# A change to a kernel

A Trainium2 kernel in Tile. Each change is traced through the code before it is run; then its result is given, and at the end why.

## The inputs

From the reference program:

~~~python
D_MODEL = 2048
BATCH = 1
SEQ = 256
DEPTH = 1
N_Q_HEADS = 16
N_KV_HEADS = 4
Q_GROUP = N_Q_HEADS // N_KV_HEADS
HEAD_DIM = 128
WINDOW = 128
BLOCK = 128
ATTN_WIDTH = N_Q_HEADS * HEAD_DIM
KV_WIDTH = N_KV_HEADS * HEAD_DIM
SSM_WIDTH = D_MODEL // 2
SSM_GROUP = 16
SSM_GROUPS = SSM_WIDTH // SSM_GROUP
SSM_STATE = 64
DT_MIN = 1e-3
DT_MAX = 1e-1
PEER_HEADS = 8
N_KEYS = 128
N_EXPERTS = N_KEYS * N_KEYS
PEER_QDIM = 256
PEER_HALF = PEER_QDIM // 2
PEER_TOPK = 16
PEER_TOKEN_BLOCK = 128
RMS_EPS = 1e-6
IN_WIDTH = ATTN_WIDTH + 2 * KV_WIDTH + SSM_WIDTH + 2 * D_MODEL
IN_SPLITS = (ATTN_WIDTH, ATTN_WIDTH + KV_WIDTH, ATTN_WIDTH + 2 * KV_WIDTH,
             ATTN_WIDTH + 2 * KV_WIDTH + SSM_WIDTH,
             ATTN_WIDTH + 2 * KV_WIDTH + SSM_WIDTH + D_MODEL)
DEPTH_2 = 2
N_MIXERS = 2
N_LAYERS_A = (DEPTH_2 + 1) // 2
N_LAYERS_B = DEPTH_2 // 2
DSA_PATTERNS = ((128, 1), (512, 4), (2048, 16))
DSA_GROUPS = len(DSA_PATTERNS)
DSA_HEADS = 16
DSA_HEAD_DIM = 128
def setup_inputs(seed=0):
    out = dict(first_inputs(seed))
    for name, value in second_inputs(seed + 1).items():
        if name != "x":
            out[name + "_2"] = value
    return out
def setup_inputs(seed=0):
    import zlib
    import numpy as np
    out = dict(_drawn_inputs(seed))
    spreads = {}
    factors = {'mix_norm_g': 4.53,
     'q_norm_g': 8.0,
     'k_norm_g': 8.0,
     'attn_sink': 5.259,
     'ssm_a_re': 8.0,
     'ssm_b_re': 3.217,
     'ssm_b_im': 3.179,
     'ssm_c_re': 3.21,
     'ssm_c_im': 3.207,
     'ffn_norm_g': 3.057,
     'mla_q_norm_2': 8.0,
     'mla_kv_norm_2': 8.0,
     'ln_g_2': 3.99,
     'ln_b_2': 3.876}
    for name, (base, spread) in spreads.items():
        noise = np.random.default_rng([zlib.crc32(name.encode()), seed]).standard_normal(out[name].shape)
        drawn = base * np.exp(spread * noise) if base else spread * noise
        out[name] = __import__('jax').numpy.asarray(drawn.astype(out[name].dtype))
    for name, factor in factors.items():
        out[name] = (out[name] * factor).astype(out[name].dtype)
    return out
~~~

## The kernel

This version passes the check below. Parts that the changes do not touch are left out, as marked.

~~~python
import math
from contextlib import ExitStack, contextmanager
import numpy as np
import concourse.bass as bass
import concourse.tile as tile
from concourse import mybir
from concourse.masks import make_identity
F32 = mybir.dt.float32
BF16 = mybir.dt.bfloat16
F32R = mybir.dt.float32r
I32 = mybir.dt.int32
U32 = mybir.dt.uint32
# ... lines 13 to 17 left out
P = 128
S = 256
D = 2048
NT = 2
KB = D // P
HEADS = 16
MAGIC = 12582912.0
NEG = 1.0e30
AHEAD = 3000
# ... lines 27 to 33 stand in the diff
    a = np.float32(v)
    c1 = (a.view(np.uint32) & np.uint32(0xFFFFF000)).view(np.float32)
    b = np.float32(v - float(c1))
    c2 = (b.view(np.uint32) & np.uint32(0xFFFFF000)).view(np.float32)
    c3 = np.float32(v - float(c1) - float(c2))
    return float(c1), float(c2), float(c3)
class ActT:
    def __init__(self, hi, lo, per=8):
        self.h, self.l, self.per = hi, lo, per
# ... lines 43 to 46 left out
    def fetch(self, n):
        while self.coming and self.done < n:
            if next(self.coming, self) is self:
                self.coming = None
            self.done += 2
    def hi(self, kb):
        return self.h[kb // self.per][:, kb % self.per, :]
    def lo(self, kb):
        return self.l[kb // self.per][:, kb % self.per, :]
def later(gen, n):
    for _ in range(n):
        yield
    yield from gen
class Lane:
    def __init__(self, rate):
        self.rate, self.credit, self.work = rate, 0.0, []
    def add(self, gen):
        self.work.append(gen)
# ... lines 65 to 76 left out
    def drain(self, left=0):
        while len(self.work) > left:
            self.step()
class Kernel:
    def __init__(self, ctx, tc, a, out):
        self.tc, self.nc, self.a, self.out = tc, tc.nc, a, out
        ep = lambda **k: ctx.enter_context(tc.tile_pool(**k))
        self.cp = ep(name="const", bufs=1)
        self.up = ep(name="units", bufs=15)
        self.wp = ep(name="wts", bufs=3)
        self.tp = ep(name="tmp", bufs=2)
        self.pa = ep(name="acc", bufs=4, space=PSUM)
        self.px = ep(name="aux", bufs=4, space=PSUM)
        self.dp = ep(name="scratch", bufs=1, space=DRAM)
        self.lanes, self.pool_lo = [], False
        self.consts()
    def lane(self, rate):
        q = Lane(rate)
        self.lanes.append(q)
        return q
# ... lines 97 to 99 left out
    def u8(self, name, shape=(P, 2048), dt=F32):
        return self.up.tile(list(shape), dt, tag="u8", name=name)
    def t4(self, name, shape=(P, 1024), dt=F32):
        return self.tp.tile(list(shape), dt, tag="t4", name=name, bufs=4)
    def t2(self, name, shape=(P, 512), dt=F32):
        return self.tp.tile(list(shape), dt, tag="t2", name=name, bufs=7)
    def t1(self, name, shape=(P, 256), dt=F32):
        return self.tp.tile(list(shape), dt, tag="t1", name=name, bufs=8)
    def t0(self, name, shape=(P, 64), dt=F32):
        return self.tp.tile(list(shape), dt, tag="t0", name=name, bufs=12)
    def tiny(self, name, shape):
        return self.tp.tile(list(shape), F32, tag="tiny", name=name, bufs=8)
    def acc(self, name="acc"):
        return self.pa.tile([P, 512], F32, tag="acc", name=name)
    def aux(self, name="aux"):
        return self.px.tile([P, 512], F32, tag="aux", name=name)
    @contextmanager
    def phase(self, name):
        with self.tc.tile_pool(name=name, bufs=1, reuse_waits="tile") as p:
            keep, self.cp = self.cp, p
            yield
            self.cp = keep
    def consts(self):
        nc, cp = self.nc, self.cp
        self.ident = cp.tile([P, P], F32, name="ident")
        make_identity(nc, self.ident)
        self.half_pi = cp.tile([P, 1], F32, name="half_pi")
# ... lines 127 to 131 left out
        with self.tc.high_priority(offset=AHEAD):
            self.nc.sync.dma_start(out=out, in_=in_)
    def copy(self, out, in_):
        self.nc.scalar.activation(out, in_, AF.Copy)
    def rsqrt(self, var, n, eps):
# ... lines 137 to 146 left out
        for k in range(3):
            src = i.bitcast(F32) if k == 0 else r
            nc.vector.scalar_tensor_tensor(q, src, -0.5, src, ALU.mult, ALU.mult)
            nc.vector.tensor_tensor(q, q, v, ALU.mult)
            nc.vector.scalar_tensor_tensor(r, q, 1.5, src, ALU.add, ALU.mult)
# ... lines 152 to 154 left out
        for tt in range(NT):
# ... lines 156 to 163 left out
    def row_stats(self, name):
        return [self.t0(name, (P, 4, 6)) for _ in range(NT)]
    def act_t(self, nk, name):
        nt = -(-nk // 8)
        k = min(nk, 8)
        hi = [self.u8(f"{name}_h{i}", (P, k, S), F32R) for i in range(nt)]
        lo = [self.u8(f"{name}_l{i}", (P, k, S), F32R) for i in range(nt)]
        return ActT(hi, lo)
    def transpose_in(self, dst, src, kbs, scale=None):
        nc = self.nc
        for k0 in kbs[::2]:
            ps = self.aux("tr")
            for j in range(2):
                for tt in range(NT):
                    o = (j * NT + tt) * P
                    nc.tensor.transpose(ps[:, o:o + P], src(tt, k0 + j), self.ident)
            if scale is None:
                pv = ps.rearrange("p (k t) -> p k t", k=2)
                i, r = divmod(k0, dst.per)
                h = dst.h[i][:, r:r + 2, :]
                self.copy(h, pv)
                nc.vector.tensor_tensor(dst.l[i][:, r:r + 2, :], pv, h.bitcast(F32), ALU.subtract)
            else:
                for j in range(2):
                    pj = ps[:, j * S:(j + 1) * S]
                    g = scale[:, k0 + j:k0 + j + 1]
                    h = dst.hi(k0 + j)
                    nc.scalar.activation(h, pj, AF.Copy, scale=g)
                    nc.vector.scalar_tensor_tensor(dst.lo(k0 + j), pj, g, h.bitcast(F32),
                                                   ALU.mult, ALU.subtract)
            yield
    def columns(self, vec, n, name, fold=False):
        nc = self.nc
        rows = self.t2(name + "_r", (n, P))
        if fold:
            self.load(rows.rearrange("k (a i) -> k a i", a=4), vec.rearrange("(a k i) -> k a i", a=4, i=32))
        else:
            self.load(rows, vec.rearrange("(k p) -> k p", p=P))
        ps = self.aux("col")
        nc.tensor.transpose(ps[:, :n], rows, self.ident[:n, :n])
# ... lines 204 to 210 stand in the diff
            if fold:
                for k in range(nk):
                    nc.sync.dma_start(out=raw[:, k], in_=w.rearrange("(a k i) n -> a k i n", a=4, i=32)[
                        :, k0 + k, :, c0:c0 + n])
            else:
                nc.sync.dma_start(out=raw, in_=w[k0 * P:(k0 + nk) * P, c0:c0 + n].rearrange(
# ... lines 217 to 245 stand in the diff
        c1, c2, c3 = _split3(k / (2.0 * math.pi))
        hr = self.t0("tn_h", (P, n), F32R)
        nc.vector.tensor_copy(hr, th)
        h = hr.bitcast(F32)
        l = self.t0("tn_l", (P, n))
        nc.vector.tensor_tensor(l, th, h, ALU.subtract)
        p = self.t0("tn_p", (P, n))
        nc.vector.tensor_scalar(p, h, c1, None, ALU.mult)
        q = self.t0("tn_q", (P, n))
        nc.vector.tensor_scalar(q, p, MAGIC, MAGIC, ALU.add, ALU.subtract)
        nc.vector.tensor_tensor(p, p, q, ALU.subtract)
# ... lines 257 to 262 left out
    def wrap(self, f, tmp):
        nc = self.nc
        nc.vector.tensor_scalar(tmp, f, MAGIC, MAGIC, ALU.add, ALU.subtract)
        nc.vector.tensor_tensor(f, f, tmp, ALU.subtract)
# ... lines 267 to 271 left out
    def exp_small(self, out, x, n):
# ... lines 273 to 277 left out
        nc.vector.tensor_scalar(k, k, MAGIC, None, ALU.subtract)
# ... lines 279 to 299 left out
    def rms_t(self, xs, st, g, name, ahead=0, fold=False):
        nc = self.nc
        h = self.act_t(KB, name)
        def make():
            with self.tc.high_priority(offset=ahead):
                r = self.rms(st)
            for c in range(4):
                xn = []
                with self.tc.high_priority(offset=ahead):
                    for tt in range(NT):
                        t = self.t2(f"{name}_n")
                        tv, xv = t, xs[tt][:, c * 512:(c + 1) * 512]
                        if fold:
# ... lines 313 to 315 left out
                        xn.append(t)
                steps = self.transpose_in(h, lambda tt, kb: xn[tt][:, (kb % 4) * P:(kb % 4 + 1) * P],
                                          range(4 * c, 4 * c + 4), g)
                for _ in range(2):
                    with self.tc.high_priority(offset=ahead):
                        next(steps)
# ... lines 322 to 348 left out
    def ssm_params(self):
        nc, a = self.nc, self.a
        N = 64
        slots = self.u8("sp", (P, 32, N))
# ... lines 353 to 361 left out
        ps = self.aux("sp")
# ... lines 363 to 421 left out
        for k in ("b_re", "b_im", "c_re", "c_im"):
            raw = self.u8("raw_" + k, (N, 2048))
# ... lines 424 to 435 left out
        for k in ("b_re", "b_im", "c_re", "c_im"):
            v = raws[k]
            if k[2] == "r":
                pair = self.u8("par_" + k[0], (P, 2, N, 16))
            dst = pair[:, 0 if k[2] == "r" else 1]
# ... lines 441 to 449 left out
    def ssm_tables(self):
# ... lines 451 to 456 left out
        for q0 in range(0, 64, 8):
# ... lines 458 to 465 left out
            sc = self.t4("ph_sc", (P, 8, 2, 64))
# ... lines 467 to 518 left out
    def ssm_states(self, fb, d, wT, sc):
# ... lines 520 to 557 left out
        lo = 0 if d else 1
# ... lines 559 to 581 left out
        self.CX, self.S = [], []
# ... lines 583 to 592 left out
        for k0 in range(0, 8, 2):
# ... lines 594 to 608 left out
    def ssm_run(self):
        nc, uT = self.nc, self.uT
        q3 = (P, 4, 2, 64)
        for fb in range(8):
# ... lines 613 to 618 left out
            kT = []
# ... lines 620 to 638 left out
            for d in range(2):
                sc = self.t2("ph", q3)
# ... lines 641 to 672 left out
        for tt in range(NT):
# ... lines 674 to 678 left out
        for tt in range(NT):
# ... lines 680 to 683 left out
    def heads_t(self, src, out, scale=None):
        nc = self.nc
        for h0 in range(0, 4, 2):
            ps = self.aux("htr")
            for j in range(2):
                for tt in range(NT):
                    o = (j * NT + tt) * P
                    nc.tensor.transpose(ps[:, o:o + P], src(tt, h0 + j), self.ident)
            pv = ps.rearrange("p (h t) -> p h t", h=2)
            if scale is None:
                self.copy(out[:, h0:h0 + 2, :], pv)
            else:
                nc.scalar.activation(out[:, h0:h0 + 2, :], pv, AF.Copy, scale=scale)
            yield
# ... lines 698 to 707 left out
    def block1_consts(self):
        nc, a, cp = self.nc, self.a, self.cp
# ... lines 710 to 721 left out
    def attention1(self, g, q, kT, v, o):
        nc = self.nc
        qT = self.t4("qT", (P, 4, S))
# ... lines 725 to 727 left out
        for tt in range(NT):
# ... lines 729 to 755 left out
        for tt, (s, inv) in enumerate(rows):
# ... lines 757 to 769 left out
    def block1(self):
# ... lines 771 to 774 left out
        hT = self.rms_t(xs, st, g, "hT", 2 * AHEAD)
# ... lines 776 to 779 left out
        att = self.lane(1.0)
        ssm.add(self.ssm_params())
        ssm.add(self.ssm_tables())
        self.pool_lo = True
# ... lines 784 to 790 left out
        kv = self.u8("kv", (P, 2, 4, S))
        kT, v = kv[:, 0], kv[:, 1].rearrange("p a b -> p (a b)").rearrange("p (t c) -> p t c", t=2)
        ps = self.dense(hT, KB, w, 2048, 512)
        k = self.head_rms(ps, "k")
        att.add(later(self.heads_t(lambda tt, h: k[:, tt, h * P:(h + 1) * P], kT, self.gk), 2))
        ps = self.dense(hT, KB, w, 2560, 512)
        for tt in range(NT):
# ... lines 798 to 800 left out
        def gate(i, c):
            ps = self.dense(hT, KB, w, 4096 + 2048 * i + c * 512, 512)
            t = self.t4("gate", (P, 2, 512))
            for tt in range(NT):
                self.copy(t[:, tt], ps[tt])
            nc.sync.dma_start(out=gates[i, :, c], in_=t)
        def gate_in(i, c):
            t = self.t4("gate_in", (P, 2, 512))
# ... lines 809 to 811 left out
        self.pool_lo = False
        ssm.drain()
# ... lines 814 to 817 left out
        for c in range(8):
            if c < 4:
                if c % 2 == 0:
                    ou = self.u8(f"o{c}", (P, 2, 2, 512))
                ps = self.dense(hT, KB, w, c * 512, 512)
                os_.append(ou[:, c % 2])
                att.add(self.attention1(c, self.head_rms(ps, "q"), kT, v, os_[c]))
            else:
                gate(1, c - 4)
        att.drain()
        for c in range(4):
            gate(0, c)
        ssm.drain()
# ... lines 831 to 833 left out
        for c in range(4):
# ... lines 835 to 838 left out
            pa = self.dense(yT, 8, a["glu_w_a"][0], c * 512, 512)
            pb = self.dense(yT, 8, a["glu_w_b"][0], c * 512, 512)
            for tt in range(NT):
                sb = self.t2("glu_b")
# ... lines 843 to 845 left out
            merged.append(m)
        oT = self.act_t(KB, "oT")
        oT.come(self.transpose_in(oT, lambda tt, kb: os_[kb // 4][:, tt, (kb % 4) * P:(kb % 4 + 1) * P], range(KB)))
        for c in range(4):
            gt = gate_in(0, c)
            ps = self.dense(oT, KB, a["w_attn_o"][0], c * 512, 512)
            for tt in range(NT):
                t = self.t2("ya")
                nc.vector.tensor_tensor(t, ps[tt], gt[:, tt], ALU.mult)
                nc.vector.tensor_tensor(merged[c][:, tt], merged[c][:, tt], t, ALU.add)
        mT = self.act_t(KB, "mT")
        mT.come(self.transpose_in(mT, lambda tt, kb: merged[kb // 4][:, tt, (kb % 4) * P:(kb % 4 + 1) * P],
                                  range(KB)))
        xs = self.load_x()
        return xs, self.add_out(mT, a["w_out"][0], xs)
    def top16(self, v, idx, s, n, name):
        nc = self.nc
        r = self.t1(name + "_rest", (P, n))
# ... lines 864 to 868 left out
    def peer_keys(self):
        nc, a = self.nc, self.a
        kT = self.u8("keysT", (P, 4, 512))
        for c in range(4):
            keys = self.t2("keys", (P, 2, 2, P))
            for f in range(2):
                self.load(keys[:, :, f, :], a[f"peer_sub_keys_{f + 1}"][0, 2 * c:2 * c + 2].rearrange("h k d -> k h d"))
            kp = self.aux("keysT")
            for h in range(2):
                for f in range(2):
                    nc.tensor.transpose(kp[:, (2 * h + f) * P:(2 * h + f + 1) * P], keys[:, h, f, :], self.ident)
            self.copy(kT[:, c], kp)
# ... lines 881 to 895 stand in the diff
            for j in range(4):
                nc.tensor.matmul(sp[:, j * P:(j + 1) * P], lhsT=qT[:, j, tt * P:(tt + 1) * P],
                                 rhs=kT[:, j * P:(j + 1) * P], start=True, stop=True)
            sc = self.t2("psc_s")
            self.copy(sc, sp)
            for h in range(2):
                v = self.t0("pv", (P, 2, 16))
                ix = self.t0("pix", (P, 2, 16), U32)
                for f in range(2):
                    self.top16(v[:, f], ix[:, f], sc[:, (2 * h + f) * P:(2 * h + f + 1) * P], P, "k")
                hh = 2 * c + h
                nc.vector.tensor_copy(R["keys"][:, tt, :, hh, :], ix)
                cand = self.t1("cand", (P, 16, 16))
                nc.vector.tensor_tensor(cand, v[:, 0, :, None].to_broadcast([P, 16, 16]),
                                        v[:, 1, None, :].to_broadcast([P, 16, 16]), ALU.add)
                self.top16(R["top"][:, tt, hh, :], R["pos"][:, tt, hh, :], cand.rearrange("p a b -> p (a b)"), 256, "c")
            yield
    def peer_select(self):
        nc, R = self.nc, self.route
        top = R["top"].rearrange("p t h k -> p (t h) k")
        e = self.t1("gate_e", (P, 16, 16))
        nc.vector.tensor_tensor(e, top, top[:, :, 0:1].to_broadcast([P, 16, 16]), ALU.subtract)
# ... lines 918 to 921 left out
        nc.vector.tensor_tensor(e, e, den[:, :, None].to_broadcast([P, 16, 16]), ALU.mult)
        pos = R["pos"].rearrange("p t h k -> p (t h k)")
        cols = [None, None, e.rearrange("p a b -> p (a b)")]
        for f in range(2):
            b = self.t1("pos_b", (P, 256), U32)
# ... lines 927 to 930 left out
            bf = self.t1("pos_f", (P, 2, 8, 16))
            nc.vector.tensor_copy(bf.rearrange("p t h k -> p (t h k)"), b)
            sel = self.t1(f"sel{f}", (P, 2, P))
            for tt in range(NT):
                eq = self.u8("pick_eq", (P, 8, 16, 16))
                nc.vector.tensor_tensor(eq, bf[:, tt, :, :, None].to_broadcast([P, 8, 16, 16]),
                                        self.ramp128[:, None, None, 0:16].to_broadcast([P, 8, 16, 16]), ALU.is_equal)
                nc.vector.tensor_tensor(eq, eq, R["keys"][:, tt, f, :, None, :].to_broadcast([P, 8, 16, 16]), ALU.mult)
                nc.vector.tensor_reduce(sel[:, tt], eq.rearrange("p h k a -> p (h k) a"), axis=AX.X, op=ALU.add)
            cols[f] = sel.rearrange("p t c -> p (t c)")
        self.route["cols"] = cols
    def peer_picks(self):
        nc, cols = self.nc, self.route["cols"]
        picks = self.cp.tile([P, 3, S], F32, name="picks")
        for k in range(3):
            ps = self.aux("pickT")
            for tt in range(NT):
                nc.tensor.transpose(ps[:, tt * P:(tt + 1) * P], cols[k][:, tt * P:(tt + 1) * P], self.ident)
            self.copy(picks[:, k], ps[:, :S])
        return picks
    def peer_route(self):
        for _ in range(N1):
            yield
        self.peer_select()
        for _ in range(N2):
            yield
        yield from self.peer_gates(self.peer_picks())
    def peer_gates(self, picks):
        nc = self.nc
        def prepare(n):
            o = self.t2("onehot", (P, 2, 2, P))
# ... lines 962 to 968 left out
        for n in range(S // 2):
# ... lines 970 to 972 left out
            ps = self.aux("gates")
# ... lines 974 to 976 left out
            self.copy(st[:, :, t0:t0 + 2].rearrange("p j t -> p t j"), ps[:, :S].rearrange("p (t j) -> p t j", t=2))
# ... lines 978 to 981 left out
    def down_rows(self, j, hf, pool):
        nc = self.nc
        w = self.a["peer_down"][0]
        src = bass.AP(tensor=w.tensor, offset=w.offset + j * D + hf * 256, ap=[[512, 4], [P * D, P], [1, 256]])
        with self.tc.high_priority(offset=AHEAD):
            raw = self.wp.tile([P, 1024], F32, tag="raw", name="rawd")
# ... lines 988 to 991 left out
            wh = self.wp.tile([P, 8, P], F32R, tag="wh", name="dh")
            wl = self.wp.tile([P, 8, P], F32R, tag="wl", name="dl")
# ... lines 994 to 1000 left out
    def peer_down(self, half, hT):
# ... lines 1002 to 1004 left out
        with self.tc.manual_schedule(engines={nc.tensor.engine}):
            for n, (j, hf) in enumerate(units):
                wh, wl = self.down_rows(half * 64 + j, hf, POOL[half](n))
# ... lines 1008 to 1013 left out
                for b in range(8):
                    kb = hf * 8 + b
# ... lines 1016 to 1024 left out
    def peer_up(self, half, A, xs):
        nc = self.nc
        rows = self.a["peer_up"][0].rearrange("(i j) d -> j i d", j=P)
        ps = [[self.acc(f"up{b}") for b in range(4)], [self.aux(f"up{b}") for b in range(4)]]
        for jq in range(16):
# ... lines 1030 to 1039 left out
            for j in range(4):
                e = jq * 4 + j
                for hf in range(2):
                    with self.tc.high_priority(offset=AHEAD):
                        raw = self.wp.tile([P, 1024], F32, tag="raw", name="rawu")
                        nc.sync.dma_start(out=raw, in_=rows[half * 64 + e, :, hf * 1024:(hf + 1) * 1024])
                        wh = self.wp.tile([P, 2, 512], F32R, tag="wh", name="uh")
                        wl = self.wp.tile([P, 2, 512], F32R, tag="wl", name="ul")
                        rv = raw.rearrange("p (b n) -> p b n", b=2)
                        self.copy(wh, rv)
                        nc.vector.tensor_tensor(wl, rv, wh.bitcast(F32), ALU.subtract)
                    for tt in range(NT):
                        wt = h[:, j, tt * P:(tt + 1) * P]
                        wlo = l[:, j, tt * P:(tt + 1) * P]
                        for b in range(2):
                            o = ps[tt][hf * 2 + b]
                            nc.tensor.matmul(o, lhsT=wt, rhs=wh[:, b], start=e == 0, stop=False)
                            nc.tensor.matmul(o, lhsT=wt, rhs=wl[:, b], start=False, stop=False)
                            nc.tensor.matmul(o, lhsT=wlo, rhs=wh[:, b], start=False, stop=e == 63)
        for tt in range(NT):
# ... lines 1060 to 1062 left out
    def peer(self, xs, st):
        nc, a, cp = self.nc, self.a, self.cp
        keysT = self.peer_keys()
        self.ramp128 = cp.tile([P, P], F32, name="ramp128")
        self.iota(self.ramp128, [[1, P]])
        g = self.columns(a["ffn_norm_g"][0], KB, "g_ffn", True)
        hT = self.rms_t(xs, st, g, "h2T", 2 * AHEAD, True)
        self.route = {"keysT": keysT, "top": cp.tile([P, 2, 8, 16], F32, name="r_top"),
                      "pos": cp.tile([P, 2, 8, 16], U32, name="r_pos"),
                      "keys": cp.tile([P, 2, 2, 8, 16], F32, name="r_keys")}
        self.gscr = self.dp.tile([P, 32, 16, 64], F32, name="gate_scratch")
        best = self.lane(1.0)
        self.pool_lo = True
        for c in range(4):
            best.add(self.peer_query(c, hT))
        best.drain()
        self.pool_lo = False
        self.lanes = []
        route = self.lane(RT)
        route.add(self.peer_route())
        for half in range(2):
            A = self.peer_down(half, hT)
            route.drain()
            self.peer_up(half, A, xs)
        self.lanes = []
    def block2_consts(self):
        nc, a, cp = self.nc, self.a, self.cp
        dist = self.t2("d2", (P, NT, S), I32)
        nc.gpsimd.iota(dist, pattern=[[P, NT], [-1, S]], base=0, channel_multiplier=1)
        fd = self.t2("d2f", (P, NT, S))
        nc.vector.tensor_copy(fd, dist)
        masks = cp.tile([P, 4, 3 * P], BF16, name="masks")
        self.mask = lambda g0, g1, tt: masks[:, g0:g1, tt * P:tt * P + (tt + 1) * P]
        bad = self.t2("d2b", (P, NT, S))
        t = self.t2("d2t", (P, NT, S))
        m = self.t2("d2m", (P, NT, S), I32)
# ... lines 1099 to 1117 left out
        inv = self.t0("inv", (P, 64))
        for i, v in enumerate(_INV):
            nc.gpsimd.memset(inv[:, i:i + 1], v)
        f = self.t1("rope_f", (P, NT, 64))
        for tt in range(NT):
            ang = self.t0("ang", (P, 64))
            nc.vector.tensor_scalar(ang, inv, pf[:, tt:tt + 1], None, ALU.mult)
            p, b = self.turns(ang, 64, 1.0)
            nc.vector.tensor_tensor(f[:, tt], p, b, ALU.add)
# ... lines 1127 to 1149 stand in the diff
        m = self.t0("sm_m", (P, nh))
        nc.vector.tensor_reduce(m, s, axis=AX.X, op=ALU.max, negate=True)
# ... lines 1152 to 1168 stand in the diff
            ps = self.dense(xT, KB, w, (3 * g + 2) * 2048 + qd * 512, 512)
            for tt in range(NT):
                self.copy(vu[:, g % 2, tt], ps[tt])
            v.append(vu[:, g % 2])
        return qk, v
    def dsa_scores(self, h, tt, qk):
        nc = self.nc
        n = (tt + 1) * P
        s = self.t4("s2", (P, 1, 3 * n))
        gs = [range(3)] if tt == 0 else [range(2), range(2, 3)]
        for gr in gs:
            sp = self.aux("sc2")[:, :len(gr) * n]
            for i, g in enumerate(gr):
                nc.tensor.matmul(sp[:, i * n:(i + 1) * n], lhsT=qk[g][:, 0, h, tt * P:(tt + 1) * P],
                                 rhs=qk[g][:, 1, h, :n], start=True, stop=True)
# ... lines 1184 to 1190 left out
    def dsa_attend(self, qd, qk, v, o):
        nc = self.nc
        units = [(h, tt) for h in range(4) for tt in range(NT)]
        ahead = self.dsa_scores(*units[0], qk)
        yield
        for i, (h, tt) in enumerate(units):
            s, den = ahead
            if i + 1 < len(units):
                ahead = self.dsa_scores(*units[i + 1], qk)
                yield
            nk = 3 * (tt + 1)
            blocks = [s[:, 0, k * P:(k + 1) * P] for k in range(nk)]
            pts = []
            for k0 in range(0, nk, 4):
                ps = self.aux("ptr")
                pts += self.probs_t(blocks[k0:k0 + 4], ps)
            op = ps[:, 384:]
            yield
            self.times_v(op, pts, [v[k // (tt + 1)][:, k % (tt + 1), h * P:(h + 1) * P] for k in range(nk)])
            c0 = qd * 512 + h * P
            nc.vector.tensor_scalar(o[tt][:, c0:c0 + P], op, den, None, ALU.mult)
            yield
    def silu_gate(self, o, ps, c0, n, p0=0):
        nc = self.nc
        for tt in range(NT):
            z = ps[tt][:, p0:p0 + n]
            t = self.t2("silu", (P, n))
            nc.scalar.activation(t, z, AF.Sigmoid)
            nc.vector.tensor_tensor(t, t, z, ALU.mult)
            oc = o[tt][:, c0:c0 + n]
            nc.vector.tensor_tensor(oc, oc, t, ALU.mult)
    def out_norm(self, y, w, xs, layer, name):
        nc, a = self.nc, self.a
        yT = self.act_t(KB, name)
        yT.come(self.transpose_in(yT, lambda tt, kb: y[tt][:, kb * P:(kb + 1) * P], range(KB)))
        gb = []
        for k in ("ln_g_2", "ln_b_2"):
# ... lines 1228 to 1230 left out
            gb.append(t)
        st = self.add_out(yT, w, xs, ALPHA)
        with self.tc.high_priority(offset=2 * AHEAD):
            mv = self.stats(st)
            r = self.rsqrt(mv[:, :, 1], NT, LN_EPS)
        xT = self.act_t(KB, name + "x") if layer == 0 else None
        pieces = [(tt, xs[tt][:, c * 512:(c + 1) * 512], gb[0][:, c * 512:(c + 1) * 512], gb[1][:, c * 512:(c + 1) * 512])
                  for c in range(4) for tt in range(NT)]
        first = pieces[:2] if layer == 0 else pieces
        for tt, x, g, b in first:
            nc.vector.scalar_tensor_tensor(x, x, mv[:, tt, 0:1], g, ALU.subtract, ALU.mult)
        for n, (tt, x, g, b) in enumerate(pieces):
            rt = r[:, tt:tt + 1]
            if n >= len(first):
                e = nc.vector if tt else nc.gpsimd
                nc.vector.tensor_scalar(x, x, mv[:, tt, 0:1], rt, ALU.subtract, ALU.mult)
# ... lines 1247 to 1251 left out
            else:
                nc.vector.scalar_tensor_tensor(x, x, rt, b, ALU.mult, ALU.add)
            if layer == 1:
                nc.sync.dma_start(out=self.out[0, tt * P:(tt + 1) * P, n // 2 * 512:(n // 2 + 1) * 512], in_=x)
        if layer == 0:
            return xT.come(self.transpose_in(xT, lambda tt, kb: xs[tt][:, kb * P:(kb + 1) * P], range(KB)))
    def x_t(self, xs, name):
        xT = self.act_t(KB, name)
        return xT.come(self.transpose_in(xT, lambda tt, kb: xs[tt][:, kb * P:(kb + 1) * P], range(KB)))
# ... lines 1261 to 1271 stand in the diff
            ps = self.dense(xT, KB, self.a["dsa_w_in_2"][0], 9 * 2048 + c * 512, 512)
            self.silu_gate(o, ps, c * 512, 512)
        self.lanes = []
        return self.out_norm(o, self.a["dsa_w_out_2"][0], xs, 0, "y2T")
    def mla_latent(self, ps, gk, name):
        nc = self.nc
        g = self.columns(self.a[gk][0], 4, name + "_g")
        t = self.t4(name, (P, NT, 512))
        st = [self.t0("st_lat", (P, 1, 6)) for _ in range(NT)]
        for tt in range(NT):
            nc.vector.bn_stats(st[tt][:, 0, :], ps[tt])
        r = self.rms(st)
        for tt in range(NT):
            nc.vector.tensor_scalar(t[:, tt], ps[tt], r[:, tt:tt + 1], None, ALU.mult)
        u = self.u8(name + "T", (P, 2, 4, S), F32R)
        c = ActT([u[:, 0]], [u[:, 1]])
# ... lines 1288 to 1323 stand in the diff
            n = (tt + 1) * P
            s = self.t2("s3", (P, 2, n))
            den = self.tiny("den3", (P, 2))
            for h in range(2):
                hs = slice(h * 64, h * 64 + 64)
                ss = self.aux("sc3")[:, :n]
                nc.tensor.matmul(ss, lhsT=qT[:, h, tt * P:(tt + 1) * P], rhs=kT[:, h, :n], start=True, stop=False)
                nc.tensor.matmul(ss, lhsT=qp[hs, tt * P:(tt + 1) * P], rhs=kpT[hs, :n], start=False, stop=True)
                nc.vector.scalar_tensor_tensor(s[:, h], ss, 192.0 ** -0.5, self.mask(3, 4, tt)[:, 0], ALU.mult, ALU.add)
            self.softmax_rows(s, 2, den)
            rows.append((s, den))
        yield
        for tt, (s, den) in enumerate(rows):
            nk = tt + 1
            pts = self.probs_t([s[:, h, k * P:(k + 1) * P] for h in range(2) for k in range(nk)], self.aux("ptr"))
            yield
            op = self.aux("o3")
            for h in range(2):
                self.times_v(op[:, h * P:(h + 1) * P], pts[h * nk:(h + 1) * nk], [v[:, k, h, :] for k in range(nk)])
                cs = slice(hp * 256 + h * P, hp * 256 + (h + 1) * P)
                oh = op[:, h * P:(h + 1) * P]
                if hp < 7:
                    nc.vector.scalar_tensor_tensor(o[tt][:, cs], oh, den[:, h:h + 1], z[tt][:, cs], ALU.mult, ALU.mult)
                else:
                    nc.vector.tensor_scalar(o[tt][:, cs], oh, den[:, h:h + 1], None, ALU.mult)
    def silu(self, z, ps, c0, n, p0=0):
        nc = self.nc
        for tt in range(NT):
            x = ps[tt][:, p0:p0 + n]
            zc = z[tt][:, c0:c0 + n]
            nc.scalar.activation(zc, x, AF.Sigmoid)
            nc.vector.tensor_tensor(zc, zc, x, ALU.mult)
    def mla(self, xs, xT):
        nc, a = self.nc, self.a
        w = a["mla_w_in_2"][0]
        lat = self.lane(1.0)
        cq, t = self.mla_latent(self.dense(xT, KB, w, 0, 512), "mla_q_norm_2", "cq")
        lat.add(later(t, 2))
        ckv, t = self.mla_latent(self.dense(xT, KB, w, 512, 512), "mla_kv_norm_2", "ckv")
        lat.add(later(t, 2))
        ps = self.dense(xT, KB, w, 1024, 448)
        lat.drain()
        z = [self.u8(f"z{tt}") for tt in range(NT)]
# ... lines 1367 to 1373 stand in the diff
        def turn():
            pk = self.aux("kpT")
            for tt in range(NT):
                nc.tensor.transpose(pk[:, tt * P:(tt + 1) * P], kp[:, tt].rearrange("p h e -> p (h e)"), self.ident)
            self.copy(kpT, pk[:, :S])
            yield
        lat.add(later(turn(), 2))
        att = self.lane(1.0)
        for k in ((384, 512), 0, 1, 2, (896, 512), 3, 4, (1408, 384), 5, 6, 7):
            if isinstance(k, tuple):
                c0, n = k
                self.silu(z, self.dense(xT, KB, w, 1088 + c0, n), c0, n)
            else:
                att.drain(1)
                att.add(self.mla_pair(k, cq, ckv, kpT, z, o))
        att.rate = 2.0
        ps = self.dense(xT, KB, w, 1088 + 1792, 256)
        att.drain()
# ... lines 1392 to 1394 left out
    def run(self):
# ... lines 1396 to 1399 left out
        with self.phase("block2_c"):
            self.block2_consts()
            xT = self.dsa(xs)
            self.mla(xs, xT)
def kernel(**inputs):
    import concourse.bacc as bacc
    from concourse.bass_utils import run_bass_kernel_spmd
    nc = bacc.Bacc("TRN2", target_bir_lowering=False, num_devices=1)
    arrays, args = {}, {}
    for name, v in inputs.items():
        v = np.ascontiguousarray(v)
        arrays["in_" + name] = v
        args[name] = nc.dram_tensor("in_" + name, v.shape, mybir.dt.from_np(v.dtype), kind="ExternalInput").ap()
# ... lines 1413 to 1417 left out
~~~

## The check

Each version is built for the chip and then run in the instruction-level simulator with its race detector on. The run must end, and the outputs must be finite and agree with the reference within bounds. A version can fail by a data race, a semaphore race, a deadlock, NaN or inf, wrong values, a read of memory that it has not written, or a refusal by the build. The simulator fills memory that was never written with NaN and refuses most reads of bytes that still belong to an earlier tile. Tile gives a tile its slot at its first write; tiles of one tag take their slots in the order in which the code first writes them, while other ready work may be reordered; a deadlock over slots is found when the kernel is built.

## Change 1, to the kernel above

~~~diff
--- before.py
+++ after.py
@@ -27,7 +27,7 @@
 RMS_EPS = 1e-6
 LN_EPS = 1e-5
 POOL = (lambda n: 8 if n < 40 else (5 + n % 2), lambda n: 4)
-N1, N2, RT = 24, 28, 1.5
+N1, N2, RT = 20, 32, 1.6
 ALPHA = float(np.float32(4.0 ** 0.25))
 _INV = [float(v) for v in (np.float32(1.0) / np.float32(10000.0) ** (np.arange(0, 128, 2, dtype=np.float32) / np.float32(128)))]
 def _split3(v):
@@ -204,7 +204,7 @@
         c = self.cp.tile([P, n], F32, name=name)
         nc.vector.tensor_copy(c, ps[:, :n])
         return c
-    def weights(self, w, k0, nk, c0, n, fold=False):
+    def weights(self, w, k0, nk, c0, n, fold=False, pair=0):
         nc = self.nc
         with self.tc.high_priority(offset=AHEAD):
             raw = self.wp.tile([P, nk, n], F32, tag="raw", name="raw")
@@ -217,29 +217,46 @@
                     "(k p) n -> p k n", p=P))
             wh = self.wp.tile([P, nk, n], F32R, tag="wh", name="wh")
             wl = self.wp.tile([P, nk, n], F32R, tag="wl", name="wl")
-            self.copy(wh, raw)
-            if self.pool_lo and nk == 2:
-                nc.vector.tensor_tensor(wl[:, 0], raw[:, 0], wh[:, 0].bitcast(F32), ALU.subtract)
-                nc.gpsimd.tensor_tensor(wl[:, 1], raw[:, 1], wh[:, 1].bitcast(F32), ALU.subtract)
-            else:
-                nc.vector.tensor_tensor(wl, raw, wh.bitcast(F32), ALU.subtract)
+            parts = [(raw, wh, wl)]
+            if pair:
+                two = lambda v: v.rearrange("p k (h e) -> p k h e", h=2)
+                parts = [(two(raw)[:, :, :, :pair], two(wh[:, :, :2 * pair]), two(wl[:, :, :2 * pair])),
+                         (two(raw)[:, :, :, pair:], two(wh[:, :, 2 * pair:]), two(wl[:, :, 2 * pair:]))]
+            for r, h, l in parts:
+                self.copy(h, r)
+                if self.pool_lo and nk == 2:
+                    nc.vector.tensor_tensor(l[:, 0], r[:, 0], h[:, 0].bitcast(F32), ALU.subtract)
+                    nc.gpsimd.tensor_tensor(l[:, 1], r[:, 1], h[:, 1].bitcast(F32), ALU.subtract)
+                else:
+                    nc.vector.tensor_tensor(l, r, h.bitcast(F32), ALU.subtract)
         return wh, wl
-    def dense(self, x, nk, w, c0, n, fold=False):
-        nc = self.nc
-        ps = [self.acc() for _ in range(NT)]
+    def products(self, x, nk, w, c0, n, jobs, fold=False, pair=0):
+        nc = self.nc
         for k0 in range(0, nk, 2):
             x.fetch(k0 + 6)
-            wh, wl = self.weights(w, k0, 2, c0, n, fold)
+            wh, wl = self.weights(w, k0, 2, c0, n, fold, pair)
             for j in range(2):
                 kb = k0 + j
-                for tt in range(NT):
-                    h = x.hi(kb)[:, tt * P:(tt + 1) * P]
-                    l = x.lo(kb)[:, tt * P:(tt + 1) * P]
-                    o = ps[tt][:, :n]
-                    nc.tensor.matmul(o, lhsT=h, rhs=wh[:, j], start=kb == 0, stop=False)
-                    nc.tensor.matmul(o, lhsT=h, rhs=wl[:, j], start=False, stop=False)
-                    nc.tensor.matmul(o, lhsT=l, rhs=wh[:, j], start=False, stop=kb == nk - 1)
+                first, last = kb == 0, kb == nk - 1
+                for o, tt, part, opens, closes in jobs:
+                    h, l = part(wh[:, j]), part(wl[:, j])
+                    if tt is None:
+                        steps = ((h, x.hi(kb)), (h, x.lo(kb)), (l, x.hi(kb)))
+                    else:
+                        xh, xl = (v[:, tt * P:(tt + 1) * P] for v in (x.hi(kb), x.lo(kb)))
+                        steps = ((xh, h), (xh, l), (xl, h))
+                    for i, (a, b) in enumerate(steps):
+                        nc.tensor.matmul(o, lhsT=a, rhs=b, start=first and opens and i == 0,
+                                         stop=last and closes and i == 2)
             self.tick()
+    def dense(self, x, nk, w, c0, n):
+        ps = [self.acc() for _ in range(NT)]
+        self.products(x, nk, w, c0, n, [(ps[tt][:, :n], tt, lambda v: v, True, True) for tt in range(NT)])
+        return ps
+    def dense_t(self, x, nk, w, c0, fold=False):
+        ps = [self.acc().rearrange("p (h t) -> p h t", h=2) for _ in range(2)]
+        self.products(x, nk, w, c0, 512, [(ps[b // 2][:, b % 2], None, lambda v, b=b: v[:, b * P:(b + 1) * P],
+                                           b % 2 == 0, b % 2 == 1) for b in range(4)], fold)
         return ps
     def turns(self, th, n, k):
         nc = self.nc
@@ -881,15 +898,14 @@
         return kT
     def peer_query(self, c, hT):
         nc, a = self.nc, self.a
-        ps = self.dense(hT, KB, a["peer_w_query"][0], c * 512, 512, True)
-        q = self.t4("pq", (P, 2, 512))
-        for tt in range(NT):
-            self.copy(q[:, tt], ps[tt])
-        return self.peer_best(c, q)
-    def peer_best(self, c, q):
-        nc, a, R = self.nc, self.a, self.route
+        ps = self.dense_t(hT, KB, a["peer_w_query"][0], c * 512, True)
         qT = self.t4("pqT", (P, 4, S))
-        yield from self.heads_t(lambda tt, h: q[:, tt, h * P:(h + 1) * P], qT)
+        for b in range(2):
+            self.copy(qT[:, 2 * b:2 * b + 2], ps[b])
+        return self.peer_best(c, qT)
+    def peer_best(self, c, qT):
+        nc, R = self.nc, self.route
+        yield
         kT = R["keysT"][:, c]
         for tt in range(NT):
             sp = self.aux("psc")
@@ -1127,23 +1143,46 @@
         self.wrap(f, self.t1("rope_w", (P, NT, 64)))
         sc = self.t1("rope_s", (P, 2, NT, 64))
         self.sincos(sc[:, 0], sc[:, 1], f)
-        self.rc = cp.tile([P, NT, 2, 64], F32, name="rope_c")
-        self.rs = cp.tile([P, NT, 2, 64], F32, name="rope_sn")
+        rc = self.t1("rope_c", (P, NT, 2, 64))
+        rs = self.t1("rope_sn", (P, NT, 2, 64))
         self.rc2 = cp.tile([P, NT, 2, 32], F32, name="rope_c2")
         self.rs2 = cp.tile([P, NT, 2, 32], F32, name="rope_sn2")
-        for c, s_, v in ((self.rc, self.rs, sc), (self.rc2, self.rs2, sc[:, :, :, ::2])):
+        for c, s_, v in ((rc, rs, sc), (self.rc2, self.rs2, sc[:, :, :, ::2])):
             for u in range(2):
                 nc.vector.tensor_copy(c[:, :, u], v[:, 1])
                 nc.vector.tensor_scalar(s_[:, :, u], v[:, 0], 1.0 if u else -1.0, None, ALU.mult)
-    def rope(self, out, x, tt, nh, half):
-        nc = self.nc
-        c, s_ = (self.rc, self.rs) if half == 64 else (self.rc2, self.rs2)
-        shape = [P, nh, 2, half]
+        self.turned = {}
+        for half, c, s_ in ((64, rc, rs), (32, self.rc2, self.rs2)):
+            tabs = []
+            for v in (c, s_[:, :, ::-1]):
+                ps = self.aux("tabT")
+                for tt in range(NT):
+                    r = self.t1("tab", (P, P // (2 * half), 2, half))
+                    nc.vector.tensor_copy(r, v[:, tt, None].to_broadcast([P, P // (2 * half), 2, half]))
+                    nc.tensor.transpose(ps[:, tt * P:(tt + 1) * P], r.rearrange("p h u e -> p (h u e)"), self.ident)
+                t = cp.tile([P, S], F32, name=f"tab{half}_{len(tabs)}")
+                self.copy(t, ps[:, :S])
+                tabs.append(t)
+            self.turned[half] = tabs
+    def rope_t(self, out, x, half):
+        nc = self.nc
+        c, s_ = self.turned[half]
+        n = x.shape[1]
+        t = self.t2("rope_u", (P, n, S))
+        for p0 in range(0, P, half):
+            q0 = p0 ^ half
+            nc.vector.tensor_tensor(t[p0:p0 + half], x[q0:q0 + half],
+                                    s_[q0:q0 + half, None].to_broadcast([half, n, S]), ALU.mult)
+        nc.vector.tensor_tensor(out, x, c[:, None].to_broadcast([P, n, S]), ALU.mult)
+        nc.gpsimd.tensor_tensor(out, out, t, ALU.add)
+    def rope(self, out, x, tt, nh):
+        nc = self.nc
+        shape = [P, nh, 2, 32]
         t = self.t2("rope_t", shape)
         o4 = out.rearrange("p h (u e) -> p h u e", u=2)
         x4 = x.rearrange("p h (u e) -> p h u e", u=2)
-        nc.vector.tensor_tensor(t, x4[:, :, ::-1, :], s_[:, tt, None].to_broadcast(shape), ALU.mult)
-        nc.vector.tensor_tensor(o4, x4, c[:, tt, None].to_broadcast(shape), ALU.mult)
+        nc.vector.tensor_tensor(t, x4[:, :, ::-1, :], self.rs2[:, tt, None].to_broadcast(shape), ALU.mult)
+        nc.vector.tensor_tensor(o4, x4, self.rc2[:, tt, None].to_broadcast(shape), ALU.mult)
         nc.gpsimd.tensor_tensor(o4, o4, t, ALU.add)
     def softmax_rows(self, s, nh, den):
         nc = self.nc
@@ -1152,17 +1191,15 @@
         for h in range(nh):
             nc.scalar.activation(s[:, h], s[:, h], AF.Exp, bias=m[:, h:h + 1], accum_out=den[:, h:h + 1])
         nc.vector.reciprocal(den, den)
-    def dsa_quad(self, qd, xT, heads):
-        nc, w = self.nc, self.a["dsa_w_in_2"][0]
+    def dsa_quad(self, qd, xT):
+        w = self.a["dsa_w_in_2"][0]
         qk, v = [], []
         for g in range(3):
             t = self.u8(f"qk{g}", (P, 2, 4, S))
             for i in range(2):
-                ps = self.dense(xT, KB, w, (3 * g + i) * 2048 + qd * 512, 512)
-                r = self.t4("roped", (P, 2, 4, P))
-                for tt in range(NT):
-                    self.rope(r[:, tt], ps[tt].rearrange("p (h e) -> p h e", h=4), tt, 4, 64)
-                heads.add(later(self.heads_t(lambda tt, h, r=r: r[:, tt, h, :], t[:, i]), 1))
+                ps = self.dense_t(xT, KB, w, (3 * g + i) * 2048 + qd * 512)
+                for b in range(2):
+                    self.rope_t(t[:, i, 2 * b:2 * b + 2], ps[b], 64)
             qk.append(t)
             if g % 2 == 0:
                 vu = self.u8(f"v{g}", (P, 2, 2, 512))
@@ -1261,11 +1298,10 @@
     def dsa(self, xs):
         xT = self.x_t(xs, "x2T")
         o = [self.u8(f"do{tt}") for tt in range(NT)]
-        heads, att = self.lane(1.0), self.lane(1.0)
+        att = self.lane(1.0)
         for qd in range(4):
-            qk, v = self.dsa_quad(qd, xT, heads)
-            heads.drain()
-            att.add(self.dsa_attend(qd, qk, v, o))
+            qk, v = self.dsa_quad(qd, xT)
+            att.add(later(self.dsa_attend(qd, qk, v, o), 1))
         for c in range(4):
             if c == 3:
                 att.drain()
@@ -1288,36 +1324,28 @@
         return c, self.transpose_in(c, lambda tt, kb: t[:, tt, kb * P:(kb + 1) * P], range(4), g)
     def mla_pair(self, hp, cq, ckv, kpT, z, o):
         nc, a = self.nc, self.a
-        psq = self.dense(cq, 4, a["mla_w_uq_2"][0], hp * 384, 384)
-        pskv = self.dense(ckv, 4, a["mla_w_ukv_2"][0], hp * 512, 512)
-        tm = self.t4("mq", (P, NT, 2, P))
-        tp = self.t1("mqp", (P, NT, 2, 64))
-        tk = self.t4("mk", (P, NT, 2, P))
+        ps = [self.acc() for _ in range(2)]
+        two = ps[0].rearrange("p (h t) -> p h t", h=2)
+        heads = lambda v: v.rearrange("p (h e) -> p h e", h=2)
+        self.products(cq, 4, a["mla_w_uq_2"][0], hp * 384, 384,
+                      [(two[:, h], None, lambda v, h=h: v[:, h * P:(h + 1) * P], h == 0, h == 1) for h in range(2)]
+                      + [(ps[1][:, :S], None, lambda v: v[:, 2 * P:], True, True)], pair=P)
+        qk = self.t4("mqk", (P, 2, 2, S))
+        self.copy(qk[:, 0], two)
+        qp = self.t1("mqpT", (P, 1, S))
+        self.rope_t(qp, ps[1][:, None, :S], 32)
+        ps = [self.acc() for _ in range(2)]
+        two = ps[0].rearrange("p (h t) -> p h t", h=2)
+        self.products(ckv, 4, a["mla_w_ukv_2"][0], hp * 512, 512,
+                      [(two[:, h], None, lambda v, h=h: heads(v)[:, h, 0:P], h == 0, h == 1) for h in range(2)]
+                      + [(ps[1][:, tt * S:(tt + 1) * S], tt, lambda v: heads(v)[:, :, P:2 * P], tt == 0, tt == 1)
+                         for tt in range(NT)])
+        self.copy(qk[:, 1], two)
         v = self.t4("mv", (P, NT, 2, P))
-        for tt in range(NT):
-            qv = psq[tt][:, :384].rearrange("p (h e) -> p h e", h=2)
-            kv = pskv[tt].rearrange("p (h e) -> p h e", h=2)
-            self.copy(tm[:, tt], qv[:, :, 0:P])
-            self.rope(tp[:, tt], qv[:, :, P:192], tt, 2, 32)
-            self.copy(tk[:, tt], kv[:, :, 0:P])
-            self.copy(v[:, tt], kv[:, :, P:2 * P])
-        return self.mla_attend(hp, tm, tp, tk, v, kpT, z, o)
-    def mla_attend(self, hp, tm, tp, tk, v, kpT, z, o):
-        nc = self.nc
-        qT = self.t2("mqT", (P, 2, S))
-        kT = self.t2("mkT", (P, 2, S))
-        qp = self.t1("mqpT", (P, S))
-        for dst, src in ((qT, tm), (kT, tk)):
-            ps = self.aux("mtr")
-            for h in range(2):
-                for tt in range(NT):
-                    nc.tensor.transpose(ps[:, (h * 2 + tt) * P:(h * 2 + tt + 1) * P], src[:, tt, h, :], self.ident)
-            self.copy(dst, ps.rearrange("p (h t) -> p h t", h=2))
-            yield
-        ps = self.aux("mtr")
-        for tt in range(NT):
-            nc.tensor.transpose(ps[:, tt * P:(tt + 1) * P], tp[:, tt].rearrange("p h e -> p (h e)"), self.ident)
-        self.copy(qp, ps[:, :S])
+        self.copy(v, ps[1].rearrange("p (k h e) -> p k h e", k=NT, h=2))
+        return self.mla_attend(hp, qk[:, 0], qp[:, 0], qk[:, 1], v, kpT, z, o)
+    def mla_attend(self, hp, qT, qp, kT, v, kpT, z, o):
+        nc = self.nc
         yield
         rows = []
         for tt in range(NT):
@@ -1367,7 +1395,7 @@
         o = [self.u8(f"mo{tt}") for tt in range(NT)]
         kp = self.t1("kpe", (P, NT, 2, 64))
         for tt in range(NT):
-            self.rope(kp[:, tt, 0:1, :], ps[tt][:, None, 0:64], tt, 1, 32)
+            self.rope(kp[:, tt, 0:1, :], ps[tt][:, None, 0:64], tt, 1)
             nc.gpsimd.tensor_copy(kp[:, tt, 1], kp[:, tt, 0])
         self.silu(z, ps, 0, 384, 64)
         kpT = self.cp.tile([P, S], F32, name="kpT")
~~~

### Trace

1. Hunks in order.
   - `N1, N2, RT` become 20, 32, 1.6.
   - `weights` gains `pair`, which reorders `wh`/`wl` columns.
   - `products` replaces the loop of `dense`. `dense_t` puts two [128,256] outputs in each acc bank.
   - `peer_query`/`peer_best` drop `pq` and the `heads_t` call.
   - `rc`, `rs` move from `cp` to tag t1. Four `tab` tiles [128,256] go into `cp`. `rope_t` is added, and `rope` is fixed at 32.
   - `dsa_quad` writes `qk` (u8) straight from PSUM. `dsa` drops the heads lane.
   - `mla_pair` uses `mqk`, `mv` (t4) and `mqpT` (t1). `mla_attend` loses its transposes.

2. Route constants. 20+32 = 52 yields, the same sum as 24+28. `peer_select` still precedes `peer_picks`, and `route.drain()` still precedes `peer_up`, which takes all four aux banks. Only the pacing moves.

3. `pair=P` on the query weights. `raw` is [128,2,384], split as h=2, e=192. Part 0 takes e 0..127 into `wh[:, :, :256]`, viewed [128,2,2,128]. Part 1 takes e 128..191 into `wh[:, :, 256:]`, viewed [128,2,2,64]. All 384 columns of `wh` and `wl` are written, in the order nope0, nope1, rope0, rope1. The jobs read `v[:, h*P:(h+1)*P]` and `v[:, 2*P:]`, which is the same order. `pool_lo` was set False in `peer`, so the whole-part subtraction runs. It is VectorE on SBUF with equal shapes on both sides.

4. Does the second group in a bank start cleanly? In `dense_t`, kb=0, b=0, i=0 has start True and b=1 has start False. On kb=0 the PE order is b0 (three), b1 (three), b2, b3. By the Trainium skill's PSUM page, `first_mm` clears the bits of the whole 2 KiB bank on the written quadrants, and a matmul without it overwrites where the bit is clear.
   - b0 clears and sets columns 0..255. b1 finds 256..511 clear, so it overwrites, then adds.
   - kb=7 has only False. kb=15 closes with b odd and i=2. No second start destroys b0, because `b % 2 == 0` gives one opener per bank.

5. Could b1's first matmul be placed ahead of b0's opener? Both read `wh[:, 0]` and `x.hi(0)`, so b1 is ready no earlier, and it comes later in the code. The two also share one bank of one tile, and bank dependencies are kept. In `mla_pair`, `two[:,0]` and `two[:,1]` both need part 0 of the same `wh`, and tt=0 and tt=1 read the same `wh` and `x.hi`. The same argument covers all of them.

6. Operands of the flipped product. lhsT = `wh` block [128 k, 128 columns], rhs = `x.hi(kb)` [128,256], out [128 columns, 256 tokens]. The terms are wh·xh, wh·xl, wl·xh, the same three as before. For `mv`: lhsT is the token block, rhs `heads(v)[:, :, P:2*P]` is [128,2,128], out is [128,256] in (h e) order. The element counts match (256). Whether the builder demands equal ranks is not shown in the printed lines; the access pattern itself is legal. `copy(v, ps[1].rearrange("p (k h e) ..."))` reads tt·256+h·128+e, which matches.

7. Peer. `qT[:, 2b:2b+2]` receives `ps[b]` [128,2,256], so `qT[:, j, t]` is column block j. That is the layout `heads_t` gave and `lhsT=qT[:, j, ...]` expects. `peer_best` no longer binds `a`, and its printed body does not use it. One `pqT` is live beside the previous one, out of four t4 slots.

8. Rope tables. For half=64, r is [128,1,2,64]; for half=32 it is [128,2,2,32] with the 64-wide pattern repeated. The transpose puts (h u e) on partitions and token tt·128+p on columns. The second table uses `s_[:, :, ::-1]`, so row q holds the sine of the other u. For p0=0, half=64: q0=64, t[0:64] = x[64:128]·s'[64:128]. s' at u=1 is s_ at u=0, namely −sin. The old rope took x4 at u=1 times s_ at u=0: equal. For half=32: p0=0,32,64,96 pair with q0=32,0,96,64, within each 64-row head. Every row of t is written before the GpSimd add reads it.

9. Legality of `rope_t`. x is PSUM and the table is SBUF, so there is one PSUM input. Both inputs start at the same q0, and there is a single SBUF tensor input, so the skill's hang condition for two SBUF inputs in different quadrants does not arise. The output starts at another 32-aligned partition. The GpSimd add takes `out` and `t`, both SBUF, so the rule against PSUM there holds.

10. t1 slots in `block2_consts`. `rope_f`, `rope_w`, `rope_s`, `rope_c`, `rope_sn`, then eight `tab`, over eight slots. Tabs 1 to 3 take the remaining slots; 4 to 6 can follow f, w and s, dead once the copies into rc, rs, rc2, rs2 are done. Tab 7 can follow `rope_c`, last read by tabs 1 and 2; tab 8 follows `rope_sn`, last read by tabs 3 and 4. Each wait is on earlier code.

11. u8 slots in `dsa`: fifteen. xs 2, xT 4, do 2 make eight, leaving seven. Quad 0 takes qk0..2 and two v, five. Quad 1 puts qk0 and v0 in the last two. Does qk1, now written right after its product instead of through the heads lane, come too early? `dsa_attend` has 1 + 7·3 + 2 = 24 yields, plus one from `later`: 26 steps. Quad 1's g=0 gives 3·8 = 24 ticks, and g=1's query product 8 more: 32 before qk1's first write. At rate 1.0, taken as one step per tick (the Lane body is left out), quad 0's attend is already in the code. The same holds for quads 2 and 3.

12. `mla` slots. `att.drain(1)` leaves one earlier pair: 2 t4 + 2 t4 = 4, the limit, with `s` on t2. The pending pair is released by its own ticks or the next drain, before a third pair allocates. Acc: two, then two, of four banks; the first two are read by `copy` and `rope_t` ahead of the second product. `mqpT` is one t1 per pair, and `rope_u` is brief.

13. Space, per partition in bytes: up 122880, wts 36864, t4 16384, t2 14336, t1 8192, t0 3072, tiny about 256: 201984. Const: ident 512 and a little. Phase 2: masks 3072, rc2+rs2 1024, tabs 4096, kpT 1024, two small columns about 64: 9280. The total is about 211808 of about 212,800. It fits by about 1 KiB; tiles in left-out lines could add to it, which the page cannot settle.

14. Leftover names. `self.rc`, `self.rs`, `heads` and the `fold` argument of `dense` have no printed user left. `rope` for `kp` uses [128,1,2,32], which `rc2[:, tt, None]` matches. `qp[hs, ...]` still spans 64 rows against `kpT[hs]`.

15. Weighing. No fault was found. The riskiest new access is the second group sharing a bank, closed by `b % 2 == 0` with the whole-bank clear. What remains is the thin space margin and the mixed-rank matmul in step 6. The forecast is a pass.

Verdict before the run: it passes the check (chance of passing: 82 in 100).

### Result

The version passed the check.

## Why change 1 passed

A near version deadlocked:

~~~text
DeadlockException: Deadlock detected!
Tile tabT_24037 (needed by I-24038, InstActivation from kernel.py::135) is waiting for a slot of tag 'tabT' (without tag= or offset=, a tile's tag is its name) of pool 'block2_c' (bufs=1); all of that tag's slots are held by tabT_24028.
Tile acc_24625 (needed by I-24633, InstMatmult from kernel.py::249) is waiting for a slot of tag 'acc' (without tag= or offset=, a tile's tag is its name) of pool 'acc' (bufs=4); all of that tag's slots are held by acc_24064, acc_24065, acc_24372, acc_24373.
[cut]
~~~

From that version to this one (the hunks that bear on the fault; 6 others are left out):

~~~diff
--- before.py
+++ after.py
@@ -1143,14 +1144,14 @@
         sc = self.t1("rope_s", (P, 2, NT, 64))
         self.sincos(sc[:, 0], sc[:, 1], f)
-        self.rc = cp.tile([P, NT, 2, 64], F32, name="rope_c")
-        self.rs = cp.tile([P, NT, 2, 64], F32, name="rope_sn")
+        rc = self.t1("rope_c", (P, NT, 2, 64))
+        rs = self.t1("rope_sn", (P, NT, 2, 64))
         self.rc2 = cp.tile([P, NT, 2, 32], F32, name="rope_c2")
         self.rs2 = cp.tile([P, NT, 2, 32], F32, name="rope_sn2")
-        for c, s_, v in ((self.rc, self.rs, sc), (self.rc2, self.rs2, sc[:, :, :, ::2])):
+        for c, s_, v in ((rc, rs, sc), (self.rc2, self.rs2, sc[:, :, :, ::2])):
             for u in range(2):
                 nc.vector.tensor_copy(c[:, :, u], v[:, 1])
                 nc.vector.tensor_scalar(s_[:, :, u], v[:, 0], 1.0 if u else -1.0, None, ALU.mult)
         self.turned = {}
-        for half, c, s_ in ((64, self.rc, self.rs), (32, self.rc2, self.rs2)):
+        for half, c, s_ in ((64, rc, rs), (32, self.rc2, self.rs2)):
             tabs = []
             for v in (c, s_[:, :, ::-1]):
@@ -1160,5 +1161,5 @@
                     nc.vector.tensor_copy(r, v[:, tt, None].to_broadcast([P, P // (2 * half), 2, half]))
                     nc.tensor.transpose(ps[:, tt * P:(tt + 1) * P], r.rearrange("p h u e -> p (h u e)"), self.ident)
-                t = cp.tile([P, S], F32, name="tabT")
+                t = cp.tile([P, S], F32, name=f"tab{half}_{len(tabs)}")
                 self.copy(t, ps[:, :S])
                 tabs.append(t)
~~~

The place that could most easily have broken is the block of rope tables. `rope_t` reads `c, s_ = self.turned[half]` throughout `dsa` and `mla_pair`, so all four [128,256] tables must be live together in a pool with `bufs=1`.

The rule is in the message: without `tag=` or `offset=`, a tile's tag is its name. `name=f"tab{half}_{len(tabs)}"` gives four tags, `tab64_0`, `tab64_1`, `tab32_0` and `tab32_1`, each with its own slot.

The near version used `name="tabT"` for all four. Its message shows `tabT_24037` waiting for the only slot, held by `tabT_24028`. The first table is freed only after its last `rope_t`, and each `rope_t` also needs the second table, so the build finds a cycle. Four `acc` tiles are held behind it, likely two `dense_t` results waiting for `rope_t`.

The same step also moves `rc` and `rs` to t1. By the printed tiles, leaving those 2,048 bytes in `cp` beside four named tables would need about 213,856 of about 212,800 bytes (not run).

The shared banks hold because only the first job in each opens (`b % 2 == 0`, `h == 0`, `tt == 0`) and only the last job closes (`b % 2 == 1`, `h == 1`, `tt == 1`). The near run stopped at build and tests nothing there.

On a chip. No chip run of this version is shown, and a pass in the simulator leaves that open.

The trace in hindsight. The forecast was right. One reason in step 5 needs a limit: between two TensorE writes "bank dependencies are kept" means queue order only, with no wait; that order is what the step needs, beside its other reason, that b1 is ready no earlier than b0 and comes later in the code. Steps 4 and 5 decided it for the shared banks, and steps 10 to 13 for slots and space: recounted, 26 attend steps against 32 ticks, and 211,808 bytes of about 212,800. The gap is the table tags: step 1 says "Four `tab` tiles [128,256] go into `cp`" and step 13 counts 4,096 bytes, which presumes four names, but no step tests the f-string against `bufs=1`. The pass settles step 6's doubt about mixed ranks and step 13's about unseen tiles. Step 11 rested on the left-out Lane body and said so.

To carry over. When a loop creates tiles in a `bufs=1` pool and keeps them all for later readers, check that each trip yields a different tag (without `tag=` or `offset=`, a different name) or that the tile's own `bufs=` gives the tag a slot for each, and count every one of those slots in the space total.
